# A change to a kernel

A Trainium2 kernel in raw Bass. Each change is traced through the code before it is run; then its result is given, and at the end why.

## The inputs

From the reference program:

~~~python
D_MODEL = 2048
BATCH = 1
SEQ = 256
DEPTH = 1
HEAD_DIM = 128
MOBA_HEADS = 8
MOBA_WIDTH = MOBA_HEADS * HEAD_DIM
MOBA_BLOCK = 256
MOBA_TOPK = 3
MOBA_Q_CHUNK = 16
DN_HEADS = 8
DN_WIDTH = DN_HEADS * HEAD_DIM
DN_CONV = 4
DN_CHUNK = 64
NORM_EPS = 1e-6
IN_SPLITS = (MOBA_WIDTH, MOBA_WIDTH, MOBA_WIDTH, MOBA_WIDTH,
             3 * DN_WIDTH, DN_WIDTH,
             DN_HEADS, DN_HEADS,
             D_MODEL, D_MODEL)
IN_WIDTH = sum(IN_SPLITS)
kernel_name = "moba_gated_deltanet_hybrid"
_drawn_inputs = setup_inputs
def setup_inputs(seed: int = 0) -> dict:
    key = jax.random.key(seed)
    ks = jax.random.split(key, 12)
    f32 = jnp.float32
    nrm = lambda k, shape, scale: jax.random.normal(k, shape, f32) * scale
    x = jax.random.normal(ks[0], (BATCH, SEQ, D_MODEL), f32)
    norm_gain = 1.0 + nrm(ks[1], (DEPTH, D_MODEL), 0.02)
    w_in = nrm(ks[2], (DEPTH, D_MODEL, IN_WIDTH), D_MODEL ** -0.5)
    conv_w = nrm(ks[3], (DEPTH, DN_CONV, 3 * DN_WIDTH), DN_CONV ** -0.5)
    a_log = jnp.log(jax.random.uniform(ks[4], (DEPTH, DN_HEADS), f32, 1.0, 16.0))
    dt = jnp.exp(jax.random.uniform(ks[5], (DEPTH, DN_HEADS), f32, math.log(1e-3), math.log(1e-1)))
    dt_bias = dt + jnp.log(-jnp.expm1(-dt))
    dn_norm_gain = 1.0 + nrm(ks[6], (DEPTH, HEAD_DIM), 0.02)
    w_branch_a = nrm(ks[7], (DEPTH, MOBA_WIDTH, D_MODEL), MOBA_WIDTH ** -0.5)
    w_branch_b = nrm(ks[8], (DEPTH, DN_WIDTH, D_MODEL), DN_WIDTH ** -0.5)
    w_out = nrm(ks[9], (DEPTH, D_MODEL, D_MODEL), D_MODEL ** -0.5)
    final_norm_gain = 1.0 + nrm(ks[10], (D_MODEL,), 0.02)
    return {"x": x, "norm_gain": norm_gain, "w_in": w_in, "conv_w": conv_w,
            "a_log": a_log, "dt_bias": dt_bias, "dn_norm_gain": dn_norm_gain,
            "w_branch_a": w_branch_a, "w_branch_b": w_branch_b, "w_out": w_out,
            "final_norm_gain": final_norm_gain}
def setup_inputs(seed=0):
    import zlib
    import numpy as np
    out = dict(_drawn_inputs(seed))
    spreads = {}
    factors = {'norm_gain': 4.98, 'dn_norm_gain': 8.0, 'final_norm_gain': 2.866}
    for name, (base, spread) in spreads.items():
        noise = np.random.default_rng([zlib.crc32(name.encode()), seed]).standard_normal(out[name].shape)
        drawn = base * np.exp(spread * noise) if base else spread * noise
        out[name] = __import__('jax').numpy.asarray(drawn.astype(out[name].dtype))
    for name, factor in factors.items():
        out[name] = (out[name] * factor).astype(out[name].dtype)
    return out
~~~

## The kernel

This version passes the check below. Parts that the changes do not touch are left out, as marked.

~~~python
from contextlib import ExitStack
import concourse.bass as bass
from concourse import mybir
ALU = mybir.AluOpType
ACT = mybir.ActivationFunctionType
AX_X = mybir.AxisListType.X
F32 = mybir.dt.float32
F32R = mybir.dt.float32r
P = 128
SEQ, D = 256, 2048
T = SEQ // P
KT = D // P
H = 8
W = H * P
CH = 512
OFF_A = 0
OFF_B = 4 * W
OFF_BETA = 8 * W
OFF_GATE = OFF_BETA + 2 * H
NG = 2 * D // CH
NC = D // CH
RING = 4
UK = 2
UNITS = 3 * KT // UK
SLOTS = 3 * KT
LEAD = 3
BU = H // UK
OU = KT // UK
FIRST_A = H * UNITS
FIRST_B = FIRST_A + NC * BU
FIRST_O = FIRST_B + NC * BU
LEVELS = 3
BS = 16
EPS = 1e-6
SCALE = float(P) ** -0.5
FAR = -1e30
C_CONV, C_G, C_CUM, C_BETA, C_REST, C_SLOPE, C_ALL = 0, 12, 14, 16, 18, 19, 20
XU = KT // UK
S_DEC, S_TURN, S_CONV, S_SILU, S_KK = 16, 18, 20, 22, 24
S_DEC_FIRST = 20
S_SPREAD = 28
SUB = {29: (0, 3), 30: (3, 5), 31: (5, 8), 32: (8, 10), 33: (10, 13), 34: (13, 15)}
S_V = 34
S_XT, S_Y, S_XY = [36, 42, 48], [38, 44, 50], [40, 46, 52]
S_Y0, S_R1, S_Y1, S_O, S_YT = 55, 57, 59, 61, 65
Q00, Q01, K01, K00, Q11, K11 = range(6)
D01R, D00, D01, D11, D11R = range(5)
M_TURN, M_QK, M_EXP, M_PT, M_PV, M_YT = 34, 36, 40, 42, 44, 46
def build(nc, x, norm_gain, w_in, conv_w, a_log, dt_bias, dn_norm_gain, w_a, w_b, w_out,
          final_gain, out):
    ctx = ExitStack()
    with ctx:
        def sb(name, shape, dt=F32):
            return ctx.enter_context(nc.sbuf_tensor(name, shape, dt))
        def sem(name):
            return ctx.enter_context(nc.semaphore(name))
# ... lines 57 to 67 left out
        x_sb = gate[:, 0:NC, :, :].rearrange("p c t n -> p (c t n)").rearrange("p (t d) -> p t d", t=T)
        last = gate[:, NC + NC // 2, :, :]
        cols = sb("cols", [P, P])
        dn_gain = sb("dn_gain", [P, P])
        alog = sb("alog", [P, H])
        dtb = sb("dtb", [P, H])
        ident = sb("ident", [P, P])
        ones = sb("ones", [P, P])
        causal = sb("causal", [P, P])
        lower = sb("lower", [P, P])
        flip = sb("flip", [P, P])
        causal_flip = sb("causal_flip", [P, P])
        later = sb("later", [P, P])
        later_flip = sb("later_flip", [P, P])
        earlier = sb("earlier", [P, P])
        blocks = sb("blocks", [P, P])
        blocks_neg = sb("blocks_neg", [P, P])
        blocks_half = sb("blocks_half", [P, P])
        delta = sb("delta", [P, BS])
        levels = sb("levels", [P, LEVELS, P])
        own = sb("own", [P, LEVELS, P])
        far = sb("far", [P, 3 * P])
        rx = sb("rx", [P, 6])
        fold = sb("fold", [4 * H, 2 * H])
        half = sb("half", [P, 4])
        tabs = sb("tabs", [P, H, C_ALL])
        hs = sb("hs", [P, C_ALL])
        ba = sb("ba", [P, T, 2 * H])
        sp = sb("sp", [P, 4, T, H])
        gl = sb("gl", [P, T, H])
        cum = sb("cum", [P, 2, T, H])
# ... lines 99 to 102 left out
        convs = sb("convs", [P, 3 * SEQ])
        baT = convs[0:4 * H, 2 * SEQ:3 * SEQ]
        rows = convs[:, 0:P]
        wba = conv[:, 0, :]
        ssk = sb("ssk", [P, T])
        ssq = sb("ssq", [P, T])
        kn = sb("kn", [P, 4, T])
        qn = sb("qn", [P, T])
        decay = sb("decay", [P, 5, P])
        vb = sb("vb", [P, T, P])
        kk = sb("kk", [P, 6, P])
        w = sb("w", [P, P])
        mt = sb("mt", [P, LEVELS, P])
        v = sb("v", [P, P])
        diag = sb("diag", [P, P])
        wc = sb("wc", [P, BS])
        spread = sb("spread", [P, BS, BS])
        lrep = sb("lrep", [P, BS, BS])
        xs = sb("xs", [P, 2, BS])
        xc = sb("xc", [P, BS])
        xe = sb("xe", [P, P])
        xo = sb("xo", [P, P])
        ysb = sb("ysb", [P, P])
        xf = sb("xf", [P, T, P])
        y = sb("y", [P, T, P])
        r1 = sb("r1", [P, P])
        so = sb("so", [P, 2])
        ro = sb("ro", [P, 2, 2])
        yb = sb("yb", [P, T, P])
        mo_nat = sb("mo_nat", [P, T, CH])
        mo_z = sb("mo_z", [P, T, P])
        moT = sb("moT", [P, 2, SEQ])
# ... lines 135 to 141 left out
        pj = [ctx.enter_context(nc.psum_tensor(f"pj{i}", [P, T, CH], F32)) for i in range(2)]
        dn_ps = ctx.enter_context(nc.psum_tensor("dn_ps", [P, 2 * CH], F32))
        mo_ps = ctx.enter_context(nc.psum_tensor("mo_ps", [P, 2 * CH], F32))
        A, B = dn_ps[:, 0:CH], dn_ps[:, CH:2 * CH]
        C, E = mo_ps[:, 0:CH], mo_ps[:, CH:2 * CH]
# ... lines 147 to 152 left out
        const_made, ident_made, const_step = sem("const_made"), sem("ident_made"), sem("const_step")
# ... lines 154 to 160 left out
        cum_done, cum_ready, tabs_ready, tabs_pool = (sem(n) for n in (
            "cum_done", "cum_ready", "tabs_ready", "tabs_pool"))
        baT_ready, ba_turned, beta_exp, table_loaded = (sem(n) for n in (
            "baT_ready", "ba_turned", "beta_exp", "table_loaded"))
        tile0_done = sem("tile0_done")
        dn_nat_ready, mo_nat_ready, gate_ready = sem("dn_nat_ready"), sem("mo_nat_ready"), sem("gate_ready")
        taps_ready, hs_ready, dec_done = sem("taps_ready"), sem("hs_ready"), sem("dec_done")
        dn_turned, conv_step, convs_ready, nat_done = (sem(n) for n in (
            "dn_turned", "conv_step", "convs_ready", "nat_done"))
        dn_z_ready, dn_zg_ready = sem("dn_z_ready"), sem("dn_zg_ready")
        dsub_ready, dexp_ready = sem("dsub_ready"), sem("dexp_ready")
        q_squared, k_squared, norm_eps, norm_inv, weight_ready, norm_ready, qn_ready = (sem(n) for n in (
            "q_squared", "k_squared", "norm_eps", "norm_inv", "weight_ready", "norm_ready", "qn_ready"))
        vb_ready, kk_done, kk_ready, mt_ready = sem("vb_ready"), sem("kk_done"), sem("kk_ready"), sem("mt_ready")
        w_ready, v_ready, vT_done = sem("w_ready"), sem("v_ready"), sem("vT_done")
        diag_ready, wc_ready, spread_ready, spread_done, lrep_ready = (sem(n) for n in (
            "diag_ready", "wc_ready", "spread_ready", "spread_done", "lrep_ready"))
        xs_set, sub_step, xc_ready = sem("xs_set"), sem("sub_step"), sem("xc_ready")
        xe_ready, xo_ready, xf_ready = sem("xe_ready"), sem("xo_ready"), sem("xf_ready")
        y_done, y_ready, xy_done = sem("y_done"), sem("y_ready"), sem("xy_done")
        y0_done, y0_ready, cross_done, r1_ready, y1_done, y1_ready, o_done = (sem(n) for n in (
            "y0_done", "y0_ready", "cross_done", "r1_ready", "y1_done", "y1_ready", "o_done"))
        o_squared, o_mean, ro_ready, yb_ready = (sem(n) for n in (
            "o_squared", "o_mean", "ro_ready", "yb_ready"))
        ybT_done, yb_hi_ready, yb_lo_ready = sem("ybT_done"), sem("yb_hi_ready"), sem("yb_lo_ready")
        mo_z_ready, mo_turned, moT_ready, qk_done = (sem(n) for n in (
            "mo_z_ready", "mo_turned", "moT_ready", "qk_done"))
        sm_ready, mx_ready, prob_ready, rsum_ready = (sem(n) for n in (
            "sm_ready", "mx_ready", "prob_ready", "rsum_ready"))
        max_step = sem("max_step")
        pt_done, pt_ready, pv_done, ya_ready = sem("pt_done"), sem("pt_ready"), sem("pv_done"), sem("ya_ready")
        yaT_done, ya_hi_ready, ya_lo_ready = sem("yaT_done"), sem("ya_hi_ready"), sem("ya_lo_ready")
# ... lines 193 to 200 left out
        def wait_chunk(eng, t, chunk, last_unit):
            if t == 0:
                eng.wait_ge(tile0_done, chunk + 1)
            else:
                eng.wait_ge(unit_used, last_unit + 1)
        def parts(number):
            spare = number - (FIRST_O + NC * OU - RING)
            if spare < 0:
                return w_hi[:, number % RING, :], w_lo[:, number % RING, :]
            cs = slice(spare % 2 * UK * CH, (spare % 2 + 1) * UK * CH)
            return tuple(m[:, :, :].rearrange("p h t -> p (h t)")[:, cs]
                         for m in ((ya_hi, ya_lo), (yb_hi, yb_lo))[spare // 2])
# ... lines 213 to 255 left out
            def chunk(wmat, c, units, first_unit):
                col = c * CH if isinstance(c, int) else sp.snap(c * CH)
                for j in range(units):
                    slot = j % RING
                    sp.wait_ge(lo_ready, c * units + (first_unit + j - RING + 1))
                    for i in reversed(range(UK)):
                        k = UK * j + i
                        sp.dma_start(w_raw[:, slot, i * CH:(i + 1) * CH],
                                     wmat[k * P:(k + 1) * P, bass.ds(col, CH)]).then_inc(w_landed[slot], 16)
# ... lines 265 to 288 left out
        def _(pool):
# ... lines 290 to 313 left out
            pool.iota(sm[:, 0:P], pattern=[[1, P]], base=0, channel_multiplier=-1,
                      allow_small_or_imprecise_dtypes=True).then_inc(const_step, 1)
            pool.iota(sm[:, P:3 * P], pattern=[[1, 2 * P]], base=-P, channel_multiplier=-1,
                      allow_small_or_imprecise_dtypes=True).then_inc(const_step, 1)
            pool.wait_ge(const_step, 14)
            pool.affine_select(out=far[:, 0:P], in_=sm[:, 0:P], compare_op=ALU.is_ge, fill=FAR, base=0,
                               pattern=[[-1, P]], channel_multiplier=1).then_inc(const_step, 1)
            pool.affine_select(out=far[:, P:3 * P], in_=sm[:, P:3 * P], compare_op=ALU.is_ge, fill=FAR, base=P,
                               pattern=[[-1, 2 * P]], channel_multiplier=1).then_inc(const_step, 1)
            done = 16
            for n in range(LEVELS):
                s = BS << n
                every = own[:, n, :].rearrange("p (b c) -> p b c", c=s)
                pool.affine_select(out=every, in_=ones[:, :].rearrange("p (b c) -> p b c", c=s), compare_op=ALU.is_ge,
                                   fill=0.0, base=0, pattern=[[-s, P // s], [0, s]],
                                   channel_multiplier=1).then_inc(const_step, 1)
                pool.wait_ge(const_step, done + 1)
                pool.affine_select(out=every, in_=every, compare_op=ALU.is_ge, fill=0.0, base=s - 1,
                                   pattern=[[s, P // s], [0, s]], channel_multiplier=-1).then_inc(const_step, 1)
                done += 2
            pool.wait_ge(const_step, done)
            pool.tensor_copy(blocks[:, :], own[:, 0, :]).then_inc(const_step, 1)
            pool.tensor_tensor(blocks_neg[:, :], ones[:, :], own[:, 0, :], ALU.subtract).then_inc(const_step, 1)
            pool.tensor_tensor(blocks_half[:, :], ident[:, :], half[:, 2:3].to_broadcast([P, P]), ALU.mult).then_inc(const_step, 1)
            pool.tensor_tensor(diag[:, 0:64], ident[:, 0:64], ident[:, 64:128], ALU.add).then_inc(const_step, 1)
            done += 4
            pool.wait_ge(const_step, done)
            pool.tensor_tensor(blocks_neg[:, :], blocks_neg[:, :], ones[:, :], ALU.subtract).then_inc(const_step, 1)
            pool.tensor_tensor(blocks_half[:, :], own[:, 0, :], blocks_half[:, :], ALU.subtract).then_inc(const_step, 1)
            pool.tensor_tensor(diag[:, 64:96], diag[:, 0:32], diag[:, 32:64], ALU.add).then_inc(const_step, 1)
            done += 3
            pool.wait_ge(const_step, done)
            pool.tensor_tensor(delta[:, :], diag[:, 64:80], diag[:, 80:96], ALU.add).then_inc(const_step, 1)
            done += 1
            for n in range(LEVELS):
                wider = own[:, n + 1, :] if n + 1 < LEVELS else ones[:, :]
                pool.tensor_tensor(levels[:, n, :], wider, own[:, n, :], ALU.subtract).then_inc(const_step, 1)
            done += LEVELS
            pool.wait_ge(const_step, done)
            for n in range(LEVELS):
                s = BS << n
# ... lines 355 to 360 left out
            for h in range(H):
                pool.memset(tabs[:, h, C_SLOPE:C_SLOPE + 1], 2.0 ** (-8.0 * (h + 1) / H) / SCALE).then_inc(tabs_pool, 1)
            pool.wait_ge(const_step, done)
            pool.memset(half[:, 0:2], -0.5).then_inc(const_made, 1)
            def inv_sqrt(dst, src, n):
                return pool.tensor_tensor(dst, src, half[:, 0:n], ALU.pow)
            def output_norm(h):
                pool.wait_ge(o_mean, h + 1)
                inv_sqrt(ro[:, 1, :], ro[:, 0, :], T).then_inc(ro_ready, 1)
            def head(h, first):
# ... lines 371 to 383 left out
                pool.tensor_tensor(dn_z[:, :, :], dn_z[:, :, :],
                                   dn_gain[:, None, :].to_broadcast([P, T, P]), ALU.mult).then_inc(dn_zg_ready, 1)
                pool.wait_ge(norm_eps, h + 1)
                if not first:
# ... lines 388 to 390 left out
                for n in range(LEVELS):
                    pool.tensor_tensor(mt[:, n, :], w[:, :], levels[:, n, :], ALU.mult).then_inc(mt_ready, 1)
                    if n == 0:
                        pool.tensor_copy(xs[:, :, :], delta[:, None, :].to_broadcast([P, 2, BS])).then_inc(xs_set, 1)
                for n in range(LEVELS):
                    pool.wait_ge(v_ready, (LEVELS + 1) * h + n + 1)
                    pool.tensor_tensor(xo[:, :], v[:, :], own[:, n, :], ALU.mult).then_inc(xo_ready, 1)
                pool.wait_ge(v_ready, (LEVELS + 1) * (h + 1))
                if not first:
# ... lines 400 to 422 left out
        def _(pe):
            def keep_busy(n):
                for _ in range(n):
                    pe.transpose(pj[1][:, 1, 0:P], ident[:, :], ident[:, :])
# ... lines 427 to 431 left out
            def turn_x(g):
                pe.wait_ge(x_landed[g], 16)
                if g == 3:
                    pe.wait_ge(cols_ready, 1)
                if g >= 4:
                    pe.wait_ge(xt_lo_ready, 2 * (g - 3))
                for q in range(4):
                    k, t = 2 * g + q // 2, q % 2
                    mm = pe.transpose(banks[g % 4][:, q * P:(q + 1) * P], x_sb[:, t, k * P:(k + 1) * P], ident[:, :])
                mm.then_inc(x_turned, 1)
            def unit(slot, number, hi, lo, k0, bank, kt_all, free, between=None):
                pe.wait_ge(lo_ready, number + 1)
                for t in range(T):
# ... lines 445 to 481 left out
            def dn_step(s, h, first=False):
# ... lines 483 to 496 left out
                        mm = pe.matmul(E[:, t * P:(t + 1) * P], hs[:, C_G + t:C_G + t + 1].to_broadcast([P, P]),
                                       causal[:, :], start=True, stop=True)
                    mm.then_inc(dec_done, 1)
                if s == S_KK:
                    pe.wait_ge(convs_ready, 3 * (h + 1))
                    pe.matmul(A, convs[:, 3 * P:4 * P], convs[:, 0:4 * P], start=True, stop=True)
                    pe.matmul(B[:, 0:2 * P], convs[:, 2 * P:3 * P], convs[:, P:3 * P], start=True, stop=True).then_inc(kk_done, 1)
                    if not first:
                        pe.wait_ge(ya_lo_ready, h)
                    for t in range(T):
                        pe.transpose(C[:, t * P:(t + 1) * P], convs[:, (4 + t) * P:(5 + t) * P], ident[:, :])
                    pe.wait_ge(dsub_ready, 5 * (h + 1))
                    for t in range(T):
                        mm = pe.transpose(E[:, t * P:(t + 1) * P], convs[:, t * P:(t + 1) * P], ident[:, :])
                    mm.then_inc(nat_done, 1)
                if s == S_SPREAD:
                    pe.wait_ge(spread_ready, h + 1)
                    pe.wait_ge(kk_ready, 3 * (h + 1))
                    pe.matmul(A[:, 0:BS * BS], blocks[:, :], spread[:, :, :].rearrange("p j i -> p (j i)"),
                              start=True, stop=True).then_inc(spread_done, 1)
                if s in S_XT:
                    pe.wait_ge(v_ready, (LEVELS + 1) * h + S_XT.index(s) + 1)
                    pe.transpose(B[:, 0:P], v[:, :], ident[:, :]).then_inc(vT_done, 1)
                if s in S_Y:
                    n = S_Y.index(s)
                    pe.wait_ge(xe_ready, LEVELS * h + n + 1)
                    pe.wait_ge(mt_ready, LEVELS * h + n + 1)
                    if n == 0:
                        pe.wait_ge(lrep_ready, h + 1)
                    pe.matmul(A[:, 0:P], mt[:, n, :], xe[:, :], start=True, stop=True).then_inc(y_done, 1)
                if s in S_XY:
                    n = S_XY.index(s)
                    pe.wait_ge(y_ready, LEVELS * h + n + 1)
                    pe.wait_ge(xo_ready, LEVELS * h + n + 1)
                    pe.matmul(B[:, P:2 * P], ysb[:, :], xo[:, :], start=True, stop=True).then_inc(xy_done, 1)
                if s == S_Y0:
                    pe.wait_ge(xf_ready, T * h + 1)
                    pe.matmul(A[:, 0:P], xf[:, 0, :], vb[:, 0, :], start=True, stop=True).then_inc(y0_done, 1)
                if s == S_R1:
                    pe.wait_ge(y0_ready, h + 1)
                    pe.matmul(B[:, P:2 * P], kk[:, Q00, :], y[:, 0, :], start=True, stop=True)
                    pe.matmul(B[:, 0:P], kk[:, K01, :], y[:, 0, :], start=True, stop=True).then_inc(cross_done, 1)
                if s == S_Y1:
                    pe.wait_ge(r1_ready, h + 1)
                    pe.wait_ge(xf_ready, T * h + T)
                    pe.matmul(A[:, P:2 * P], xf[:, 1, :], r1[:, :], start=True, stop=True).then_inc(y1_done, 1)
                if s == S_O:
                    pe.wait_ge(y1_ready, h + 1)
                    pe.matmul(B[:, 2 * P:3 * P], kk[:, Q01, :], y[:, 0, :], start=True, stop=False)
                    pe.matmul(B[:, 2 * P:3 * P], kk[:, Q11, :], y[:, 1, :], start=False, stop=True).then_inc(o_done, 1)
                if s == S_YT:
                    pe.wait_ge(yb_ready, T * h + T)
# ... lines 549 to 551 left out
            def mo_step(s, h, first=False):
# ... lines 553 to 560 left out
                if s == M_QK:
                    pe.wait_ge(moT_ready, h + 1)
                    pe.wait_ge(q_squared, T * h + T)
                    pe.matmul(E[:, 0:P], moT[:, 0, 0:P], moT[:, 1, 0:P], start=True, stop=True)
                    pe.matmul(E[:, P:3 * P], moT[:, 0, P:2 * P], moT[:, 1, :], start=True, stop=True).then_inc(qk_done, 1)
                if s == M_PT:
                    pe.wait_ge(prob_ready, T * h + T)
# ... lines 568 to 570 left out
                if s == M_PV:
# ... lines 572 to 574 left out
                    pe.matmul(E[:, P:2 * P], probT[:, P:2 * P], v[0], start=True, stop=False)
                    pe.matmul(E[:, P:2 * P], probT[:, 2 * P:3 * P], v[1], start=False, stop=True).then_inc(pv_done, 1)
                if s == M_YT:
                    pe.wait_ge(ya_ready, T * h + T)
# ... lines 579 to 581 left out
            def beta_decay_inputs():
                pe.wait_ge(const_made, 1)
                pe.wait_ge(wba_hi_ready, 1)
                pe.wait_ge(wba_lo_ready, 2)
                n = 2 * H
                for k in range(KT):
                    pe.matmul(E[0:2 * n, 0:SEQ], wba_parts[:, k, :, :].rearrange("p e n -> p (e n)"), xt_hi[:, k, :],
                              start=(k == 0), stop=False)
                    mm = pe.matmul(E[0:n, 0:SEQ], wba_parts[:, k, 0, :], xt_lo[:, k, :], start=False, stop=(k == KT - 1))
                mm.then_inc(ba_done, 1)
            def beta_decay_turned():
                pe.wait_ge(baT_ready, 1)
                n = 2 * H
                for t in range(T):
                    mm = pe.matmul(C[:, t * n:(t + 1) * n], baT[:, t * P:(t + 1) * P], fold[:, :], start=True, stop=True)
                mm.then_inc(ba_turned, 1)
            def cumulate():
                pe.wait_ge(g_ready, 1)
                pe.wait_ge(beta_ready, 2)
                g = gl[:, :, :].rearrange("p t h -> p (t h)")
                pe.matmul(C[:, 64:64 + T * H], causal[:, :], g, start=True, stop=True)
                pe.matmul(C[:, 128:128 + T * H], ones[:, :], g, start=True, stop=True)
                pe.matmul(C[:, 192:192 + H], causal_flip[:, :], gl[:, 1, :], start=True, stop=True)
                pe.matmul(C[:, 256:256 + H], flip[:, :], beta[:, 1, :], start=True, stop=True).then_inc(cum_done, 1)
            def iteration(h, first):
                for j in range(1 if first else 0, UNITS):
                    c = j // (KT // UK)
                    k0 = (j % (KT // UK)) * UK
                    def free(t, c=c):
                        if c == 0:
                            if not first:
                                pe.wait_ge(gate_ready, T * h - T + t + 1)
                        if c == 1 and not first:
                            pe.wait_ge(mo_nat_ready, T * h - T + t + 1)
                        if c == 2:
                            pe.wait_ge(dn_nat_ready, T * h + t + 1)
                    if first and j < XU:
                        pe.wait_ge(xt_lo_ready, UK * j + UK)
                    def between(t, j=j):
                        s = T * j + t
                        if not first:
                            dn_step(s + SLOTS, h - 1)
                        dn_step(s, h, first)
                        mo_step(s, h, first)
                        if first and s == 2 * XU - 2:
                            beta_decay_turned()
                        if first and s == 2 * XU + 1:
                            cumulate()
# ... lines 630 to 640 left out
                    def free(t):
                        if number == 0:
                            pe.wait_ge(gate_ready, T * (H - 1) + t + 1)
                        elif number == 1:
                            pe.wait_ge(mo_nat_ready, T * H)
                        else:
                            pe.wait_ge(a_gated, T * (number - 2) + t + 1)
                    def between(t, j=j):
                        dn_step(dn + T * j + t + SLOTS, H - 1)
# ... lines 650 to 654 left out
            def turn_merged(c):
                pe.wait_ge(merged, T * c + T)
                ps = [dn_ps, mo_ps][c % 2]
                if c >= 2:
                    pe.wait_ge(mT_lo_ready, 2 * (c - 1))
                for half in range(2):
                    for q in range(4):
                        i, t = 2 * half + q // 2, q % 2
                        mm = pe.transpose(ps[:, (4 * half + q) * P:(4 * half + q + 1) * P],
                                          gate[:, NC + c, t, i * P:(i + 1) * P], ident[:, :])
                    mm.then_inc(mT_done, 1)
            for c in range(NC):
                def free(t, c=c):
                    if c < 2:
                        pe.wait_ge(a_gated, T * (c + 2) + t + 1)
                    else:
                        pe.wait_ge(b_gated, T * (c - 2) + t + 1)
# ... lines 672 to 678 left out
                def free(t, c=c):
                    if c < 2:
                        pe.wait_ge(b_gated, T * (c + 2) + t + 1)
                    else:
                        pe.wait_ge(sum_ready, T * (c - 2) + t + 1)
# ... lines 684 to 708 left out
        def _(act):
            def split(slot, number, landed, first=False):
                act.wait_ge(w_landed[slot], landed - 16 if slot == 0 else landed)
                if not first:
                    act.wait_ge(unit_used, number - RING + 1)
                act.activation(w_hi[:, slot, :], w_raw[:, slot, :], ACT.Copy).then_inc(hi_ready, 1)
            act.wait_ge(ident_made, 1)
            act.activation(fr[:, 0, 0:1], ident[:, 0:1], ACT.Copy).then_inc(table_loaded, 1)
            act.wait_ge(cols_ready, 1)
            x_banks = [A, B, C, E]
            for g in range(XU):
                act.wait_ge(x_turned, g + 1)
                for k in (2 * g, 2 * g + 1):
                    act.activation(xt_hi[:, k, :], x_banks[g % 4][:, (k % 2) * SEQ:(k % 2 + 1) * SEQ], ACT.Copy,
                                   scale=cols[:, 96 + k:97 + k]).then_inc(xt_hi_ready, 1)
                    if k == 0:
                        act.wait_ge(first_landed, 16)
                        act.activation(w_hi[:, 0, 0:CH], w_raw[:, 0, 0:CH], ACT.Copy).then_inc(first_hi, 1)
                    if k == 1:
                        act.wait_ge(w_landed[0], 16)
                        act.activation(w_hi[:, 0, CH:], w_raw[:, 0, CH:], ACT.Copy).then_inc(hi_ready, 1)
                if g > 0:
                    split(g % RING, g, (g // RING + 1) * 32, g < RING)
            def start_stats():
                act.wait_ge(wba_landed, 16)
                act.activation(wba_parts[:, :, 0, :], wba[:, :].rearrange("p (k n) -> p k n", k=KT),
                               ACT.Copy).then_inc(wba_hi_ready, 1)
                act.activation(gate[:, NC:NC + NC // 2, :, :].rearrange("p c t n -> p (c t n)"), x_sb[:, 0, :], ACT.Square,
                               accum_out=rx[:, 0:1]).then_inc(x_squared_act, 1)
            def tables():
                act.wait_ge(ba_done, 1)
                act.activation(baT[:, :], E[0:4 * H, 0:SEQ], ACT.Copy).then_inc(baT_ready, 1)
                act.wait_ge(rx_ready, 1)
                act.wait_ge(ba_turned, 1)
# ... lines 743 to 753 left out
            def dn_step(s, h, first=False):
# ... lines 755 to 779 left out
                    act.activation(dn_z[:, :, :], dn_nat[:, :, 3 * P:4 * P], ACT.Silu).then_inc(dn_z_ready, 1)
                if s == S_KK:
                    act.wait_ge(nat_done, h + 1)
                    if not first:
                        act.wait_ge(qn_ready, h)
                    for t in range(T):
                        act.activation(dn_nat[:, t, 0:P], E[:, t * P:(t + 1) * P], ACT.Square,
                                       accum_out=ssq[:, t:t + 1]).then_inc(q_squared, 1)
                if s == S_KK + 2:
                    act.wait_ge(norm_ready, h + 1)
                    if not first:
                        act.wait_ge(r1_ready, h)
                    for t in range(T):
                        act.activation(vb[:, t, :], C[:, t * P:(t + 1) * P], ACT.Copy,
                                       scale=kn[:, 3, t:t + 1]).then_inc(vb_ready, 1)
                if s == S_SPREAD:
                    act.wait_ge(spread_done, h + 1)
                    if not first:
                        act.wait_ge(sub_step, 2 * (BS - 1) * h)
                    act.activation(lrep[:, :, :].rearrange("p j i -> p (j i)"), A[:, 0:BS * BS], ACT.Copy).then_inc(lrep_ready, 1)
                if s in S_Y:
                    act.wait_ge(y_done, LEVELS * h + S_Y.index(s) + 1)
                    act.activation(ysb[:, :], A[:, 0:P], ACT.Copy).then_inc(y_ready, 1)
                if s == S_Y0:
                    act.wait_ge(y0_done, h + 1)
                    if not first:
                        act.wait_ge(o_done, h)
                    act.activation(y[:, 0, :], A[:, 0:P], ACT.Copy).then_inc(y0_ready, 1)
                if s == S_Y1:
                    act.wait_ge(y1_done, h + 1)
                    act.activation(y[:, 1, :], A[:, P:2 * P], ACT.Copy).then_inc(y1_ready, 1)
                if s == S_O:
                    act.wait_ge(o_done, h + 1)
                    if not first:
                        act.wait_ge(o_mean, h)
# ... lines 815 to 817 left out
                if s == S_YT:
                    act.wait_ge(ybT_done, h + 1)
                    act.activation(yb_hi[:, bass.ds(h, 1), :].rearrange("p a n -> p (a n)"), A[:, 0:SEQ],
                                   ACT.Copy).then_inc(yb_hi_ready, 1)
            def mo_step(s, h, first=False):
                if s == M_TURN - 2:
# ... lines 824 to 830 left out
                if s == M_TURN:
                    act.wait_ge(mo_turned, h + 1)
                    act.activation(moT[:, :, :].rearrange("p a t -> p (a t)"), C, ACT.Copy).then_inc(moT_ready, 1)
                    if not first:
                        act.wait_ge(ya_ready, T * h)
# ... lines 836 to 844 left out
                if s == M_PT:
                    act.wait_ge(pt_done, h + 1)
                    act.activation(probT[:, :], C[:, 0:3 * P], ACT.Copy).then_inc(pt_ready, 1)
                if s == M_YT:
                    act.wait_ge(yaT_done, h + 1)
                    act.activation(ya_hi[:, bass.ds(h, 1), :].rearrange("p a n -> p (a n)"), C[:, 0:SEQ],
                                   ACT.Copy).then_inc(ya_hi_ready, 1)
            def gates(h, t):
                wait_chunk(act, t, 3 * h + 2, UNITS * h + UNITS - 1)
                act.activation(gate[:, bass.ds(h, 1), t, :].rearrange("p a n -> p (a n)"), pj[0][:, t, :],
                               ACT.Copy, scale=rx[:, 4 + t:5 + t]).then_inc(gate_ready, 1)
            def iteration(h, first):
                for s in range(SLOTS):
# ... lines 858 to 875 left out
            def tail_split(n):
                if n < FIRST_O + NC * OU - RING:
                    split(n % RING, n, (n // RING + 1) * 32)
                else:
                    slot = n % RING
                    act.wait_ge(w_landed[slot], (n // RING + 1) * 32 - (16 if slot == 0 else 0))
                    act.activation(parts(n)[0], w_raw[:, slot, :], ACT.Copy).then_inc(hi_ready, 1)
            for c in range(NC):
                for j in range(BU):
# ... lines 885 to 892 left out
            def merged_hi(c):
                ps = [dn_ps, mo_ps][c % 2]
                for half in range(2):
                    act.wait_ge(mT_done, 2 * c + half + 1)
                    act.activation(xt_hi[:, 4 * c + 2 * half:4 * c + 2 * half + 2, :].rearrange("p k t -> p (k t)"),
                                   ps[:, half * CH:(half + 1) * CH], ACT.Copy).then_inc(mT_hi_ready, 1)
            for n in range(NC * BU):
                tail_split(FIRST_B + n + LEAD)
                if n % BU == 2 and n > BU:
                    merged_hi(n // BU - 1)
            def squares(c):
                for t in range(T):
                    act.wait_ge(sum_ready, T * c + t + 1)
                    if T * c + t >= 2:
                        act.wait_ge(f_squared, T * c + t - 1)
                    act.activation(sq[:, t, :], gate[:, c, t, :], ACT.Square,
                                   accum_out=fs[:, t, c:c + 1]).then_inc(f_squared, 1)
# ... lines 910 to 917 left out
            act.wait_ge(fr_ready, T)
            act.activation(gate[:, 0, 1, :], gate[:, 0, 1, :], ACT.Copy, scale=fr[:, 2, 1:2]).then_inc(y_act, 1)
        @block.vector
        def _(dve):
            def split(slot, number, first=False):
                dve.wait_ge(hi_ready, number + 1)
                dve.tensor_tensor(w_lo[:, slot, :], w_raw[:, slot, :], w_hi[:, slot, :].bitcast(F32),
                                  ALU.subtract).then_inc(lo_ready, 1)
# ... lines 926 to 943 left out
            def start_stats():
# ... lines 945 to 951 left out
                n = 2 * H
                dve.tensor_tensor(fold[:, :], ident[0:2 * n, 0:n], ident[0:2 * n, n:2 * n], ALU.add).then_inc(wba_lo_ready, 1)
                dve.tensor_tensor_reduce(gate[:, NC + NC // 2:2 * NC, :, :].rearrange("p c t n -> p (c t n)"),
                                         x_sb[:, 1, :], x_sb[:, 1, :], 1.0, 0.0, ALU.mult,
                                         ALU.add, rx[:, 1:2]).then_inc(x_squared, 1)
                dve.wait_ge(x_squared, 1)
                dve.wait_ge(x_squared_act, 1)
                dve.tensor_scalar(rx[:, 2:4], rx[:, 0:2], 1.0 / D, EPS, ALU.mult, ALU.add).then_inc(rx_mean, 1)
            def tables():
                dve.wait_ge(ba_ready, T)
                dve.wait_ge(small_landed, 48)
                dve.tensor_tensor(sp[:, 0, :, :], ba[:, :, H:2 * H], dtb[:, None, :].to_broadcast([P, T, H]),
                                  ALU.add).then_inc(tab_step, 1)
                dve.wait_ge(tab_step, 1)
                dve.scalar_tensor_tensor(out=sp[:, 1, :, :], in0=sp[:, 0, :, :], scalar=-1.0, in1=sp[:, 0, :, :],
                                         op0=ALU.mult, op1=ALU.min).then_inc(tab_step, 1)
                dve.wait_ge(beta_exp, 1)
                dve.tensor_scalar(ba[:, :, 0:H], ba[:, :, 0:H], 1.0, None, ALU.add).then_inc(beta_ready, 1)
                dve.wait_ge(beta_ready, 1)
                dve.reciprocal(beta[:, :, :], ba[:, :, 0:H]).then_inc(beta_ready, 1)
                dve.wait_ge(tab_act, 3)
                dve.scalar_tensor_tensor(out=sp[:, 3, :, :], in0=sp[:, 0, :, :], scalar=0.0, in1=sp[:, 2, :, :],
                                         op0=ALU.max, op1=ALU.add).then_inc(tab_step, 1)
                dve.wait_ge(tab_step, 3)
                dve.scalar_tensor_tensor(out=gl[:, :, :], in0=sp[:, 3, :, :], scalar=-1.0,
# ... lines 977 to 993 left out
            def dn_step(s, h, first=False):
                if s == (S_DEC_FIRST if first else S_DEC):
                    dve.wait_ge(dec_done, h + 1)
                    if not first:
                        dve.wait_ge(kk_ready, 3 * h)
                    e1 = E[:, P:2 * P]
                    e1_flip = E[:, 2 * P - 1:P - 1:-1]
                    for block, t, e, mask in ((D00, 0, E[:, 0:P], later), (D11, 1, e1, later_flip),
                                              (D11R, 1, e1_flip, earlier)):
                        dve.scalar_tensor_tensor(out=decay[:, block, :], in0=e,
                                                 scalar=hs[:, C_CUM + t:C_CUM + t + 1], in1=mask[:, :],
                                                 op0=ALU.subtract, op1=ALU.add).then_inc(dsub_ready, 1)
                    for block, e in ((D01, e1), (D01R, e1_flip)):
                        dve.tensor_scalar(decay[:, block, :], e, hs[:, C_REST:C_REST + 1],
                                          0.0, ALU.add, ALU.min).then_inc(dsub_ready, 1)
                if s in (S_TURN, S_CONV):
                    if s == S_TURN:
# ... lines 1011 to 1014 left out
                    for back in ((0, 1) if s == S_TURN else (2, 3)):
                        for p in range(3):
                            tap = hs[:, C_CONV + 4 * p + 3 - back:C_CONV + 4 * p + 4 - back]
                            u_ = dn_ps[:, p * SEQ:(p + 1) * SEQ]
                            if back == 0:
                                dve.tensor_scalar(conv[:, p, :], u_, tap, None, ALU.mult).then_inc(conv_step, 1)
                            else:
                                dve.wait_ge(conv_step, 12 * h + 3 * (back - 1) + p + 1)
                                dve.scalar_tensor_tensor(out=conv[:, p, back:SEQ], in0=u_[:, 0:SEQ - back], scalar=tap,
                                                         in1=conv[:, p, back:SEQ], op0=ALU.mult,
                                                         op1=ALU.add).then_inc(conv_step, 1)
                if s == S_KK:
                    dve.wait_ge(kk_done, h + 1)
# ... lines 1028 to 1034 left out
                    dve.wait_ge(k_squared, T * (h + 1))
                    dve.tensor_scalar(kn[:, 0, :], ssk[:, :], EPS, None, ALU.add).then_inc(norm_eps, 1)
                    dve.wait_ge(norm_eps, h + 1)
                    dve.reciprocal(kn[:, 1, :], kn[:, 0, :]).then_inc(norm_inv, 1)
# ... lines 1039 to 1046 left out
                    for half, at in ((0, P), (1, 0)):
                        dve.scalar_tensor_tensor(
                            out=kk[:, 2 * half:2 * half + 2, :].rearrange("p b n -> p (b n)"),
                            in0=A[:, half * SEQ:(half + 1) * SEQ], scalar=kn[:, 2, 0:1], in1=rows[:, at:at + SEQ],
                            op0=ALU.mult, op1=ALU.mult).then_inc(kk_ready, 1)
                    dve.scalar_tensor_tensor(
                        out=kk[:, Q11:K11 + 1, :], in0=B[:, 0:2 * P].rearrange("p (a n) -> p a n", a=2),
                        scalar=kn[:, 2, 1:2], in1=decay[:, D11:D11R + 1, :],
                        op0=ALU.mult, op1=ALU.mult).then_inc(kk_ready, 1)
                if s == S_KK + 2:
                    dve.wait_ge(kk_ready, 3 * (h + 1))
                    dve.tensor_tensor(w[:, :], kk[:, K00, :], kk[:, K11, :], ALU.add).then_inc(w_ready, 1)
                    dve.wait_ge(w_ready, h + 1)
                    dve.tensor_tensor(diag[:, :], w[:, :], blocks_neg[:, :], ALU.mult).then_inc(diag_ready, 1)
                    dve.wait_ge(diag_ready, h + 1)
                    if not first:
                        dve.wait_ge(spread_done, h)
                    dve.tensor_reduce(wc[:, :], diag[:, :].rearrange("p (b i) -> p i b", i=BS), AX_X, ALU.add).then_inc(wc_ready, 1)
                    dve.wait_ge(wc_ready, h + 1)
                    dve.tensor_tensor(spread[:, :, :], wc[:, None, :].to_broadcast([P, BS, BS]),
                                      delta[:, :, None].to_broadcast([P, BS, BS]), ALU.mult).then_inc(spread_ready, 1)
                    dve.wait_ge(q_squared, T * (h + 1))
                    if not first:
                        dve.wait_ge(o_mean, h)
                    dve.tensor_scalar(qn[:, :], ssq[:, :], EPS, EPS * P, ALU.add, ALU.mult).then_inc(qn_ready, 1)
                if s in SUB:
                    if SUB[s][0] == 0:
                        dve.wait_ge(lrep_ready, h + 1)
                        dve.wait_ge(xs_set, h + 1)
                    for n in range(*SUB[s]):
                        for t, j, later_rows in ((0, n, slice(n + 1, BS)), (1, BS - 1 - n, slice(0, BS - 1 - n))):
                            if n:
                                dve.wait_ge(sub_step, 2 * (BS - 1) * h + 2 * n - 1 + t)
                            dve.scalar_tensor_tensor(out=xs[:, t, later_rows], in0=lrep[:, j, later_rows],
                                                     scalar=xs[:, t, j:j + 1], in1=xs[:, t, later_rows],
                                                     op0=ALU.mult, op1=ALU.add).then_inc(sub_step, 1)
                if s == S_V:
                    dve.wait_ge(sub_step, 2 * (BS - 1) * (h + 1))
                    dve.tensor_tensor(xc[:, :], xs[:, 0, :], xs[:, 1, :], ALU.add).then_inc(xc_ready, 1)
                    dve.wait_ge(xc_ready, h + 1)
                    if not first:
                        dve.wait_ge(xf_ready, T * h)
                    dve.tensor_tensor(v[:, :].rearrange("p (b i) -> p b i", i=BS), xc[:, None, :].to_broadcast([P, P // BS, BS]),
                                      blocks_half[:, :].rearrange("p (b i) -> p b i", i=BS), ALU.mult).then_inc(v_ready, 1)
                if s in S_XT:
                    n = S_XT.index(s)
                    dve.wait_ge(vT_done, LEVELS * h + n + 1)
                    dve.tensor_tensor(xe[:, :], B[:, 0:P], own[:, n, :], ALU.mult).then_inc(xe_ready, 1)
                if s in S_XY:
                    dve.wait_ge(xy_done, LEVELS * h + S_XY.index(s) + 1)
# ... lines 1097 to 1102 left out
                if s == S_O + 1:
# ... lines 1104 to 1107 left out
                    dve.scalar_tensor_tensor(out=ro[:, 0, :], in0=so[:, :], scalar=1.0 / P, in1=qn[:, :],
                                             op0=ALU.mult, op1=ALU.add).then_inc(o_mean, 1)
                    dve.wait_ge(dn_zg_ready, h + 1)
                    dve.wait_ge(ro_ready, h + 1)
# ... lines 1112 to 1120 left out
            def mo_step(s, h, first=False):
                if s == M_QK:
# ... lines 1123 to 1126 left out
                    dve.scalar_tensor_tensor(out=sm[:, :], in0=far[:, :], scalar=hs[:, C_SLOPE:C_SLOPE + 1],
                                             in1=E[:, 0:3 * P], op0=ALU.mult, op1=ALU.add).then_inc(sm_ready, 1)
                    dve.wait_ge(sm_ready, h + 1)
                    dve.tensor_reduce(mx[:, 4:5], sm[:, 0:P], AX_X, ALU.max).then_inc(max_step, 1)
                    dve.tensor_reduce(mx[:, 5:6], sm[:, P:3 * P], AX_X, ALU.max).then_inc(max_step, 1)
                    dve.wait_ge(max_step, 2 * h + 2)
                    dve.tensor_scalar(mx[:, 0:2], mx[:, 4:6], -SCALE, None, ALU.mult).then_inc(mx_ready, 1)
                if s == M_EXP + 1:
                    dve.wait_ge(prob_ready, T * h + T)
# ... lines 1136 to 1168 left out
            def tail_split(n):
                if n < FIRST_O + NC * OU - RING:
                    split(n % RING, n)
                else:
                    dve.wait_ge(hi_ready, n + 1)
                    hi, lo = parts(n)
                    dve.tensor_tensor(lo, w_raw[:, n % RING, :], hi.bitcast(F32), ALU.subtract).then_inc(lo_ready, 1)
            def gate_a(c):
                for t in range(T):
                    wait_chunk(dve, t, 3 * H + c, FIRST_A + BU * c + BU - 1)
                    dve.wait_ge(sig_ready, c + 1)
                    dve.tensor_tensor(gate[:, c, t, :], gate[:, c, t, :], pj[c % 2][:, t, :], ALU.mult).then_inc(a_gated, 1)
            def gate_b(c):
                for t in range(T):
                    wait_chunk(dve, t, 3 * H + NC + c, FIRST_B + BU * c + BU - 1)
                    g = gate[:, NC + c, t, :]
                    dve.tensor_tensor(g, g, pj[c % 2][:, t, :], ALU.mult).then_inc(b_gated, 1)
                    dve.wait_ge(b_gated, T * c + t + 1)
                    dve.tensor_tensor(g, g, gate[:, c, t, :], ALU.add).then_inc(merged, 1)
            for c in range(NC):
                for j in range(BU):
# ... lines 1190 to 1194 left out
            def merged_lo(c):
                ps = [dn_ps, mo_ps][c % 2]
                for half in range(2):
                    dve.wait_ge(mT_hi_ready, 2 * c + half + 1)
                    ks = slice(4 * c + 2 * half, 4 * c + 2 * half + 2)
                    dve.tensor_tensor(xt_lo[:, ks, :].rearrange("p k t -> p (k t)"), ps[:, half * CH:(half + 1) * CH],
                                      xt_hi[:, ks, :].rearrange("p k t -> p (k t)").bitcast(F32),
                                      ALU.subtract).then_inc(mT_lo_ready, 1)
# ... lines 1203 to 1210 left out
            def residual(c, t):
                dve.wait_ge(x_again[c], 16)
                wait_chunk(dve, t, 3 * H + 2 * NC + c, FIRST_O + OU * c + OU - 1)
                g = gate[:, c, t, :]
                dve.tensor_tensor(g, g, pj[c % 2][:, t, :], ALU.add).then_inc(sum_ready, 1)
            fg = gate[:, NC:NC + NC // 2, :, :].rearrange("p c t n -> p (c t n)")
            for n in range(NC * OU - LEAD):
# ... lines 1218 to 1241 left out
_INS = ['x', 'norm_gain', 'w_in', 'conv_w', 'a_log', 'dt_bias', 'dn_norm_gain', 'w_branch_a', 'w_branch_b',
        'w_out', 'final_norm_gain']
def kernel(**inputs):
# ... lines 1245 to 1250 left out
    for name in _INS:
# ... lines 1252 to 1255 left out
        args.append(nc.dram_tensor(f"in_{name}_dram", a.shape, _mybir.dt.from_np(a.dtype), kind="ExternalInput").ap())
    o = nc.dram_tensor("out_dram", (SEQ, D), F32, kind="ExternalOutput").ap()
# ... lines 1258 to 1261 left out
~~~

## The check

Each version is built for the chip and then run in the instruction-level simulator with its race detector on. The run must end, and the outputs must be finite and agree with the reference within bounds. A version can fail by a data race, a semaphore race, a deadlock, NaN or inf, wrong values, a read of memory that it has not written, or a refusal by the build. The simulator fills memory that was never written with NaN and refuses most reads of bytes that still belong to an earlier tile.

## Change 1, to the kernel above

~~~diff
--- before.py
+++ after.py
@@ -38,7 +38,6 @@
 XU = KT // UK
 S_DEC, S_TURN, S_CONV, S_SILU, S_KK = 16, 18, 20, 22, 24
 S_DEC_FIRST = 20
-S_SPREAD = 28
 SUB = {29: (0, 3), 30: (3, 5), 31: (5, 8), 32: (8, 10), 33: (10, 13), 34: (13, 15)}
 S_V = 34
 S_XT, S_Y, S_XY = [36, 42, 48], [38, 44, 50], [40, 46, 52]
@@ -80,7 +79,6 @@
         later = sb("later", [P, P])
         later_flip = sb("later_flip", [P, P])
         earlier = sb("earlier", [P, P])
-        blocks = sb("blocks", [P, P])
         blocks_neg = sb("blocks_neg", [P, P])
         blocks_half = sb("blocks_half", [P, P])
         delta = sb("delta", [P, BS])
@@ -115,8 +113,8 @@
         mt = sb("mt", [P, LEVELS, P])
         v = sb("v", [P, P])
         diag = sb("diag", [P, P])
-        wc = sb("wc", [P, BS])
-        spread = sb("spread", [P, BS, BS])
+        wc = sb("wc", [P, BS, 2])
+        turned = sb("turned", [P, BS, 2 * BS])
         lrep = sb("lrep", [P, BS, BS])
         xs = sb("xs", [P, 2, BS])
         xc = sb("xc", [P, BS])
@@ -173,8 +171,8 @@
             "q_squared", "k_squared", "norm_eps", "norm_inv", "weight_ready", "norm_ready", "qn_ready"))
         vb_ready, kk_done, kk_ready, mt_ready = sem("vb_ready"), sem("kk_done"), sem("kk_ready"), sem("mt_ready")
         w_ready, v_ready, vT_done = sem("w_ready"), sem("v_ready"), sem("vT_done")
-        diag_ready, wc_ready, spread_ready, spread_done, lrep_ready = (sem(n) for n in (
-            "diag_ready", "wc_ready", "spread_ready", "spread_done", "lrep_ready"))
+        diag_ready, wc_ready, turned_ready, lrep_ready = (sem(n) for n in (
+            "diag_ready", "wc_ready", "turned_ready", "lrep_ready"))
         xs_set, sub_step, xc_ready = sem("xs_set"), sem("sub_step"), sem("xc_ready")
         xe_ready, xo_ready, xf_ready = sem("xe_ready"), sem("xo_ready"), sem("xf_ready")
         y_done, y_ready, xy_done = sem("y_done"), sem("y_ready"), sem("xy_done")
@@ -332,11 +330,10 @@
                                    pattern=[[s, P // s], [0, s]], channel_multiplier=-1).then_inc(const_step, 1)
                 done += 2
             pool.wait_ge(const_step, done)
-            pool.tensor_copy(blocks[:, :], own[:, 0, :]).then_inc(const_step, 1)
             pool.tensor_tensor(blocks_neg[:, :], ones[:, :], own[:, 0, :], ALU.subtract).then_inc(const_step, 1)
             pool.tensor_tensor(blocks_half[:, :], ident[:, :], half[:, 2:3].to_broadcast([P, P]), ALU.mult).then_inc(const_step, 1)
             pool.tensor_tensor(diag[:, 0:64], ident[:, 0:64], ident[:, 64:128], ALU.add).then_inc(const_step, 1)
-            done += 4
+            done += 3
             pool.wait_ge(const_step, done)
             pool.tensor_tensor(blocks_neg[:, :], blocks_neg[:, :], ones[:, :], ALU.subtract).then_inc(const_step, 1)
             pool.tensor_tensor(blocks_half[:, :], own[:, 0, :], blocks_half[:, :], ALU.subtract).then_inc(const_step, 1)
@@ -509,11 +506,6 @@
                     for t in range(T):
                         mm = pe.transpose(E[:, t * P:(t + 1) * P], convs[:, t * P:(t + 1) * P], ident[:, :])
                     mm.then_inc(nat_done, 1)
-                if s == S_SPREAD:
-                    pe.wait_ge(spread_ready, h + 1)
-                    pe.wait_ge(kk_ready, 3 * (h + 1))
-                    pe.matmul(A[:, 0:BS * BS], blocks[:, :], spread[:, :, :].rearrange("p j i -> p (j i)"),
-                              start=True, stop=True).then_inc(spread_done, 1)
                 if s in S_XT:
                     pe.wait_ge(v_ready, (LEVELS + 1) * h + S_XT.index(s) + 1)
                     pe.transpose(B[:, 0:P], v[:, :], ident[:, :]).then_inc(vT_done, 1)
@@ -521,8 +513,6 @@
                     n = S_Y.index(s)
                     pe.wait_ge(xe_ready, LEVELS * h + n + 1)
                     pe.wait_ge(mt_ready, LEVELS * h + n + 1)
-                    if n == 0:
-                        pe.wait_ge(lrep_ready, h + 1)
                     pe.matmul(A[:, 0:P], mt[:, n, :], xe[:, :], start=True, stop=True).then_inc(y_done, 1)
                 if s in S_XY:
                     n = S_XY.index(s)
@@ -792,11 +782,6 @@
                     for t in range(T):
                         act.activation(vb[:, t, :], C[:, t * P:(t + 1) * P], ACT.Copy,
                                        scale=kn[:, 3, t:t + 1]).then_inc(vb_ready, 1)
-                if s == S_SPREAD:
-                    act.wait_ge(spread_done, h + 1)
-                    if not first:
-                        act.wait_ge(sub_step, 2 * (BS - 1) * h)
-                    act.activation(lrep[:, :, :].rearrange("p j i -> p (j i)"), A[:, 0:BS * BS], ACT.Copy).then_inc(lrep_ready, 1)
                 if s in S_Y:
                     act.wait_ge(y_done, LEVELS * h + S_Y.index(s) + 1)
                     act.activation(ysb[:, :], A[:, 0:P], ACT.Copy).then_inc(y_ready, 1)
@@ -1059,12 +1044,16 @@
                     dve.wait_ge(w_ready, h + 1)
                     dve.tensor_tensor(diag[:, :], w[:, :], blocks_neg[:, :], ALU.mult).then_inc(diag_ready, 1)
                     dve.wait_ge(diag_ready, h + 1)
-                    if not first:
-                        dve.wait_ge(spread_done, h)
-                    dve.tensor_reduce(wc[:, :], diag[:, :].rearrange("p (b i) -> p i b", i=BS), AX_X, ALU.add).then_inc(wc_ready, 1)
+                    dve.tensor_reduce(wc[:, :, :], diag[:, :].rearrange("p (b e i) -> p i e b", e=2, i=BS), AX_X, ALU.add
+                                      ).then_inc(wc_ready, 1)
                     dve.wait_ge(wc_ready, h + 1)
-                    dve.tensor_tensor(spread[:, :, :], wc[:, None, :].to_broadcast([P, BS, BS]),
-                                      delta[:, :, None].to_broadcast([P, BS, BS]), ALU.mult).then_inc(spread_ready, 1)
+                    dve.transpose(turned[:, :, :].rearrange("p i n -> p (i n)"),
+                                  wc[:, :, :, None].to_broadcast([P, BS, 2, BS])).then_inc(turned_ready, 1)
+                    dve.wait_ge(turned_ready, h + 1)
+                    if not first:
+                        dve.wait_ge(sub_step, 2 * (BS - 1) * h)
+                    dve.tensor_tensor(lrep[:, :, :], turned[:, :, 0:BS].rearrange("p i j -> p j i"),
+                                      turned[:, :, BS:2 * BS].rearrange("p i j -> p j i"), ALU.add).then_inc(lrep_ready, 1)
                     dve.wait_ge(q_squared, T * (h + 1))
                     if not first:
                         dve.wait_ge(o_mean, h)
~~~

### Trace

1. The hunks in order.
 - The constant `S_SPREAD` goes.
 - The SBUF tensor `blocks` goes.
 - `wc` grows to [P, 16, 2]; `spread` [P, 16, 16] goes; `turned` [P, 16, 32] appears.
 - Semaphores `spread_ready` and `spread_done` go; `turned_ready` appears.
 - GpSimd: the copy into `blocks` goes and `done += 4` becomes `done += 3`.
 - TensorE: the matmul into A[:, 0:256] goes, with its waits on `spread_ready` and `kk_ready`; the `lrep_ready` wait at the first S_Y goes.
 - ScalarE: the copy A to `lrep` goes, with its waits on `spread_done` and `sub_step`.
 - VectorE: a four-dim `tensor_reduce`, a `transpose`, a wait on `sub_step`, and an add that writes `lrep` and raises `lrep_ready`.

2. GpSimd counts. `done` starts at 16 and gains 2 for each of three levels, so it is 22. Three instructions remain in the batch (`blocks_neg`, `blocks_half`, `diag[:, 0:64]`), so 25 is reached and waited for. The next batch gives 28, `delta` 29, `levels` 32. Each printed wait matches its increments. Lines 355 to 360 are left out; they sit between printed uses of `done`.

3. Old value of `lrep`. `wc[p,i]` summed `diag` over all eight blocks. Since `blocks_neg` ends as (1 − own) − 1 = −own, only p's own block of 16 columns survives. `spread[p,j,i] = wc[p,i]*delta[p,j]`, and `delta` is one where p mod 16 equals j. The matmul with `blocks` summed over p's block, so `lrep[p',j,i]` was `wc[16*block(p')+j, i]`.

4. New reduce. `"p (b e i) -> p i e b"` with e=2, i=16 gives b=4: steps 1, 16, 32 and counts 16, 2, 4. The X axis is b, and the result [P,16,2] fits `wc`. For p=37, block 2, columns 32 to 47: b=1, e=0. So `wc[37,i,0]` holds the row's entry and `wc[37,i,1]` is zero. In general the entry appears at e = (p mod 32)//16. The sum has one nonzero term.

5. New transpose. The input `wc[:, :, :, None].to_broadcast([P, BS, 2, BS])` streams 16·2·16 = 512 elements; the output is 512 columns. Each i supplies one group of 32 columns: 16 copies at e=0, then 16 at e=1. The Trainium skill's VectorE page states that this engine transposes independent 32×32 blocks. Both 128 and 512 divide by 32. Therefore `turned[32q+c, i, n] = wc[32q+n, i, c//16]`.
 For partition 37 (q=1, c=5): n=0..15 gives `wc[32..47, i, 0]`, real entries; n=16..31 gives `wc[48..63, i, 0]`, zeros. For partition 127 (q=3, c=31): n=0..15 gives `wc[96..111, i, 1]`, zeros; n=16..31 gives `wc[112..127, i, 1]`, real entries.

6. New add. Both halves are viewed as `"p i j -> p j i"`, shape [P,16,16]. Partition 37, j=0 gets `wc[32,i,0]`; j=15 gets `wc[47,i,0]`. Partition 127, j=15 gets `wc[127,i,1]`. That equals step 3's `wc[16*block(p')+j, i]`, and the axis order j, i is what `lrep[:, j, later_rows]` expects.

7. Could an operand be illegal? All are fp32 in SBUF and start at partition 0, so the two-input add has one start quadrant. No output overlaps an input. The transpose input has three free dims, one of step 0. The Trainium skill does not say whether a step of 0 or fp32 is barred there, nor how the builder compares a 4-D input with a 2-D output; this remains a risk, not a finding.

8. Read-after-write on VectorE. Reduce raises `wc_ready`, then `dve.wait_ge(wc_ready, h + 1)` precedes the transpose. The transpose raises `turned_ready`, awaited before the add. The add raises `lrep_ready`; `dve.wait_ge(lrep_ready, h + 1)` opens SUB. Each semaphore rises once per head, so h=0 needs 1 and h=7 needs 8. VectorE's missing same-engine visibility is covered by waits in all three places.

9. Write-after-read across heads. `lrep` of head h overwrites bytes read by head h−1's substitution. `dve.wait_ge(sub_step, 2 * (BS - 1) * h)` demands 30h, and SUB makes 15 trips of 2 per head: 30 at h=1, 210 at h=7, all earlier on this queue. `turned` is rewritten after the previous add, which SUB's `lrep_ready` wait retired. `wc` is rewritten after the previous transpose, retired by `turned_ready`. The dropped `spread_done` guarded the vanished `spread`.

10. Removed TensorE wait `kk_ready` 3(h+1): does a PSUM write now overtake VectorE's `kk` reads of A and B? The next printed writer there is S_XT at s=36, into B[:, 0:P], which waits `v_ready`. VectorE issues that v at S_V=34 after `sub_step`, after SUB, after `dve.wait_ge(kk_ready, 3 * (h + 1))` at s=26. S_Y at 38 writes A after `xe_ready`, later on the same chain. Ordered by chain.

11. Removed `lrep_ready` wait at S_Y: it protected ScalarE's read of A, which no longer exists. It also ordered TensorE behind ScalarE's earlier `vb` copies. Who orders `vb` before S_Y0's `matmul(A[:, 0:P], xf[:, 0, :], vb[:, 0, :])`, which itself waits only for `xf_ready`? ScalarE writes `vb` at s=26; its `ysb` copy at S_Y=38 raises `y_ready` later on the same queue, strict FIFO by the skill. TensorE waits `y_ready` 3h+1 at S_XY=40, well before 55. That supplies the same kind of order the old `lrep_ready` gave.

12. The mo steps on C and E. M_TURN at 34 comes before the removed S_Y wait, and the removed waits at s=28 referred to VectorE only, not to ScalarE's `vb` read of C. Its own waits are in left-out lines of `mo_step`. M_QK at 36 prints `moT_ready` and `q_squared`, which cover E.

13. Removed ScalarE waits. Through `spread_done` ScalarE learned of VectorE's progress to s=26. `y_done` at s=38 comes after `xe_ready`, a later VectorE point, so it carries at least that. Between 28 and 38, printed ScalarE writes are `moT` (after `mo_turned`, and the preceding head's QK reads on TensorE's in-order matmul queue); M_TURN−2 is left out. The `sub_step` wait guarded only the `lrep` write, now on VectorE.

14. Deadlock? The new VectorE chain waits on its own earlier instructions only. The former round trip VectorE, TensorE, ScalarE, VectorE disappears, so no cycle gains an edge. `xs_set` from GpSimd depends on `w_ready`, unchanged and earlier.

15. Space and names. Per partition: +64 for `wc`, +2048 for `turned`, −1024 for `spread`, −512 for `blocks`: +576 bytes. The total cannot be formed, as allocations are left out. No printed line still uses `blocks`, `spread` or `S_SPREAD`.

16. Weighing. No fault follows from the printed lines. The riskiest access is the block transpose of a broadcast `wc`; its values close by steps 5 and 6, and its order by `dve.wait_ge(turned_ready, h + 1)`. The riskiest removed order, `vb` into S_Y0, closes by the `y_ready` wait. The forecast is a pass, with a builder refusal of the transpose operand as the leading residual risk.

Verdict before the run: it passes the check (chance of passing: 83 in 100).

### Result

The version passed the check. It also gave the right result on a Trainium2 chip.

## Why change 1 passed

A near version deadlocked:

~~~text
DeadlockException: Deadlock detected!
simulate(): machine quiescent with 25 timeline(s) still parked — deadlock:
  core 0 I-1059: parked on SemWait { wait: SyncWait { sync_type: semaphore, id: 121, ant_name: Some("const_made"), wait_mode: sem_ge_imm, wait_value: Some(1), wait_reg: None }, receive_overhead_ns: 12 }
  core 0 I-2875: parked on SemWait { wait: SyncWait { sync_type: semaphore, id: 135, ant_name: Some("ba_done"), wait_mode: sem_ge_imm, wait_value: Some(1), wait_reg: None }, receive_overhead_ns: 8 }
[cut]
~~~

From that version to this one:

~~~diff
--- before.py
+++ after.py
@@ -334,5 +334,5 @@
             pool.tensor_tensor(blocks_half[:, :], ident[:, :], half[:, 2:3].to_broadcast([P, P]), ALU.mult).then_inc(const_step, 1)
             pool.tensor_tensor(diag[:, 0:64], ident[:, 0:64], ident[:, 64:128], ALU.add).then_inc(const_step, 1)
-            done += 4
+            done += 3
             pool.wait_ge(const_step, done)
             pool.tensor_tensor(blocks_neg[:, :], blocks_neg[:, :], ones[:, :], ALU.subtract).then_inc(const_step, 1)
~~~

The easiest place to break was the count of `const_step` on GpSimd. The change removes one counted instruction, `pool.tensor_copy(blocks[:, :], own[:, 0, :])`, so the literal after it must drop by one. `done` starts at 16 and the three levels add two each, giving 22. Three increments remain before the next wait, so the semaphore stops at 25, and `done += 3` makes `pool.wait_ge(const_step, done)` ask for 25.

The near version kept `done += 4`. It asked for 26, and the only further increments come from GpSimd instructions behind that wait. GpSimd therefore never reached `pool.memset(half[:, 0:2], -0.5).then_inc(const_made, 1)`. That fits the message: I-1059 is parked on `const_made`, likely TensorE's wait in `beta_decay_inputs`, and I-2875 on `ba_done`, likely ScalarE's wait in `tables`, a semaphore that the matmuls of `beta_decay_inputs` raise. The rule comes from the code: a wait cannot ask for more than the increments that can precede it.

The new data path also holds. The VectorE page's 32×32 block transpose turns `wc`, split by half-block, into the rows that the `blocks` matmul used to gather. The waits on `wc_ready`, `turned_ready` and `sub_step` order it.

The trace in hindsight. The forecast was right. Step 2 decided it: 16 + 6 = 22, three more give 25, then 28, 29 and 32; the near version's deadlock is what one extra in that count does. The recounts agree: 15 substitution trips of two make 30 per head, and 64 + 2048 − 1024 − 512 = 576 bytes.

The pass settles step 7's doubt: the builder accepts the fp32 transpose with a step-0 input, and the simulator and the chip gave right values.

Steps 12 and 13 rested partly on left-out lines of `mo_step`, step 14 on the unseen wait before GpSimd's use of `w`, and step 2 on unseen lines before `const_made`.

To carry over. When a change removes an instruction that increments a counted semaphore, recount every later wait whose literal or running total included it. A total one too high parks the engine if the only further increments stand behind that wait on its own queue.
